# A change to a kernel

A Trainium2 kernel in raw Bass. Each change is traced through the code before it is run; then its result is given, and at the end why.

## The inputs

From the reference program:

~~~python
D_MODEL = 1024
BATCH = 1
SEQ = 256
DEPTH = 2
HEAD_DIM = 64
SWA_HEADS = 6
SWA_KV_HEADS = 2
SWA_WINDOW = 128
SWA_BLOCK = 128
SSD_HEADS = 6
SSD_HEAD_DIM = 64
SSD_D_INNER = SSD_HEADS * SSD_HEAD_DIM
SSD_GROUPS = 2
SSD_STATE = 64
SSD_CONV = 5
SSD_CHUNK = 128
DIFF_HEADS = 4
DIFF_QK_DIM = 32
DIFF_V_DIM = 2 * DIFF_QK_DIM
DIFF_Q_BLOCK = 128
N_ALIBI_HEADS = SWA_HEADS + DIFF_HEADS
A_Q_DIM = SWA_HEADS * HEAD_DIM
A_KV_DIM = SWA_KV_HEADS * HEAD_DIM
SSD_BC_DIM = SSD_GROUPS * SSD_STATE
SSD_CONV_DIM = SSD_D_INNER + 2 * SSD_BC_DIM
SSD_DT_DIM = 2 * SSD_HEADS
DIFF_QK_WIDTH = DIFF_HEADS * 2 * DIFF_QK_DIM
DIFF_V_WIDTH = DIFF_HEADS * DIFF_V_DIM
D_IN = A_Q_DIM + 2 * A_KV_DIM + SSD_D_INNER + SSD_CONV_DIM + SSD_DT_DIM + 2 * DIFF_QK_WIDTH + DIFF_V_WIDTH
D_MIX = A_Q_DIM + SSD_D_INNER + DIFF_V_WIDTH
N_EXPERT_GROUPS = 4
EXPERTS_PER_GROUP = 8
N_EXPERTS = N_EXPERT_GROUPS * EXPERTS_PER_GROUP
EXPERT_TOP_K = 2
D_FF_EXPERT = 512
NORM_EPS = 1e-6
~~~

The reference program's inputs, by name, type and shape:

~~~text
x: float32 [1, 256, 1024]
attn_norm_w: float32 [2, 1024]
w_in: float32 [2, 1024, 2444]
swa_sink: float32 [2, 6]
ssd_conv_w: float32 [2, 5, 640]
ssd_conv_b: float32 [2, 640]
ssd_dt_bias: float32 [2, 2, 6]
ssd_a_log: float32 [2, 2, 6]
ssd_d: float32 [2, 6]
ssd_norm_w: float32 [2, 384]
diff_lambda: float32 [2, 4, 32]
diff_subln_w: float32 [2, 64]
w_out: float32 [2, 1024, 1024]
ffn_norm_w: float32 [2, 1024]
w_router_group: float32 [2, 1024, 4]
b_router_group: float32 [2, 4]
w_router_expert: float32 [2, 1024, 32]
b_router_expert: float32 [2, 32]
w_gate: float32 [2, 32, 1024, 512]
w_up: float32 [2, 32, 1024, 512]
w_down: float32 [2, 32, 512, 1024]
final_norm_w: float32 [1024]
~~~

## The kernel

This version passes the check below. Parts that the changes do not touch are left out, as marked.

~~~python
import math
from contextlib import ExitStack
import concourse.bass as bass
from concourse import mybir
ALU = mybir.AluOpType
ACT = mybir.ActivationFunctionType
AX_X = mybir.AxisListType.X
F32 = mybir.dt.float32
BF16 = mybir.dt.bfloat16
I32 = mybir.dt.int32
P = 128
DEPTH, SEQ, D = 2, 256, 1024
TT = SEQ // P
KC = D // P
EPS = 1e-6
NEG = -1e30
A_H, A_KV, A_D = 6, 2, 64
REP = A_H // A_KV
WINDOW = 128
S_H, S_P, S_N, S_G, TAPS = 6, 64, 64, 2, 5
S_IN = S_H * S_P
S_REP = S_H // S_G
C_H, C_QK, C_V = 4, 32, 64
A_Q, A_K = A_H * A_D, A_KV * A_D
S_CONV = S_IN + 2 * S_G * S_N
CC = S_CONV // P
O_AQ = 0
O_AK = O_AQ + A_Q
O_AV = O_AK + A_K
O_Z = O_AV + A_K
O_XBC = O_Z + S_IN
O_DT = O_XBC + S_CONV
O_CQ = O_DT + 2 * S_H
O_CK = O_CQ + 2 * C_H * C_QK
O_CV = O_CK + 2 * C_H * C_QK
D_IN = O_CV + C_H * C_V
D_MIX = A_Q + S_IN + C_H * C_V
MC = D_MIX // P
SLOPE = [2.0 ** (-8.0 * (i + 1) / (A_H + C_H)) for i in range(A_H + C_H)]
A_SCALE, C_SCALE = A_D ** -0.5, C_QK ** -0.5
W_IN_PIECES = [(O_XBC, 512), (O_XBC + 512, O_CK - O_XBC - 512), (O_AQ, O_AV), (O_AV, O_XBC - O_AV), (O_CK, D_IN - O_CK)]
W_OUT_PIECES = [(0, 512), (512, 512)]
OUT_ROWS = MC // 2
PIECES = len(W_IN_PIECES) + len(W_OUT_PIECES)
PW = 512
NG, EPG = 4, 8
NE = NG * EPG
FF = 512
FC = FF // P
SLOTS = 32
NQ = P // SLOTS
GQ, DQ = FF // NQ, D // NQ
MORE = SEQ // SLOTS - 1
HALF = KC // 2
CHUNK = KC * PW
RING = 8
WEIGHTS = ([("in", n) for n in range(len(W_IN_PIECES))] + [("out", n) for n in range(len(W_OUT_PIECES))]
           + [(part, e) for e in range(NE) for part in ("gate", "up", "down")])
PLACE = {c: n for n, c in enumerate(WEIGHTS)}
K_AN, K_FN, K_CW, K_CB = 0, KC, 2 * KC, 2 * KC + CC * TAPS
NCOL = K_CB + CC
R_SN = 0
R_SL = R_SN + S_IN
R_D = R_SL + C_V
R_DTB = R_D + S_H
R_AL = R_DTB + 2 * S_H
R_SK = R_AL + 2 * S_H
R_LP = R_SK + A_H
R_LI = R_LP + 4 * C_QK
R_RB = R_LI + 2
NROW = R_RB + NG + NE
ORDER = """
    sq xn xT.0 xT.1 xT.2 xT.3 xT.4 xT.5 xT.6 xT.7 par xbc.0 conv.0 silu.0 xbc.1 xbc.2 conv.1 xbc.3 silu.1 conv.2
    conv.3 xbc.4 dt silu.2 conv.4 cq.0 xs.0 cq.1 aq.0 silu.3 dta aq.1 xs.1 lam silu.4 aq.2 cum ak cb.0 xdt cb.1 sc.0
    nm.0 row.0.0 row.0.1 sc.1 vz.0 nm.1 row.1.0 y.0 pT.0 row.1.1 row.2.0 row.2.1 sc.2 y.1 row.3.0 row.3.1 zs.0 sc.3
    pT.1 y.2 nm.2 vz.1 nm.3 y.3 row.4.0 row.4.1 sc.4 row.5.0 zs.1 row.5.1 ck.0 y.4 ck.1 nm.4 sc.5 pT.2 y.5 pT.3 sc.6
    cv nm.5 oa.0 ybn pT.4 pT.5 sc.7 oa.1 yT.0 sc.8 nm.6 yT.1 oa.2 sc.9 sc.10 nm.7 sc.11 pT.6 outA.0 sc.12 pT.7
    outA.1 nm.8 sc.13 od.0 od.1 nm.9 pT.8 outA.2 pT.9 od.2 od.3 ycn outA.3 cT outB.0 outB.1 outB.2
    outB.3 xc2.0 xc2.1 xc2.2 xc2.3 fT.0 fT.1 fT.2 fT.3 sq2 xn2 lg seed route rank hot ov
"""
STEPS = [(name, *map(int, index)) for name, *index in (step.split(".") for step in ORDER.split())]
ON_PE = {"xT", "xbc", "dt", "cq", "aq", "ak", "cum", "xs", "cb", "row", "sc", "y", "vz", "pT", "ck", "cv", "oa", "od",
         "yT", "cT", "outA", "outB", "fT", "lg", "seed", "rank", "ov"}
ON_DVE = {"xc2", "hot", "sq", "xn", "par", "lam", "dt", "dta", "conv", "silu", "cum", "xdt", "row", "sc", "nm", "y", "zs", "ybn", "ycn", "sq2",
          "xn2", "lg", "route", "rank", "ov"}
ON_ACT = {"sq", "xn", "par", "lam", "dta", "silu", "row", "sc", "vz", "zs", "pT", "ck", "cv", "oa", "od", "yT", "cT", "cq",
          "aq", "ak", "xs", "cb", "sq2", "xn2", "route"}
def shared(step):
    return step[0] in ("xT", "xbc", "fT")
def on(engine, step):
    if engine == "pe":
        return step[0] in ON_PE
    if shared(step):
        return (step[1] % 2 == 0) == (engine == "act")
    return step[0] in (ON_DVE if engine == "dve" else ON_ACT)
COUNT = {e: {} for e in ("pe", "act", "dve")}
for _e in COUNT:
    for _s in STEPS:
        if on(_e, _s):
            COUNT[_e][_s] = len(COUNT[_e]) + 1
FREED_BY = [("xbc", 3), ("cq", 1), ("ak",), ("vz", 1), ("cv",), ("outA", NQ - 1), ("outB", NQ - 1)]
PE_STEPS = list(COUNT["pe"])
FIRST_OUT = PE_STEPS.index(("outA", 0))
BANK, HELD = {}, {}
_last, _n = {}, 0
for _i, _s in enumerate(PE_STEPS):
    if _s[0] == "seed":
        continue
    if _s[0] in ("outA", "outB"):
        BANK[_s] = _s[1]
    elif _s[0] == "ov":
        BANK[_s] = 7
    else:
        BANK[_s] = _n % 8 if _i < FIRST_OUT else 4 + _n % 4
        _n += 1
    if BANK[_s] in _last and _s[0] != "outB":
        HELD[_s] = _last[BANK[_s]]
    _last[BANK[_s]] = _s
def reader(step):
    if shared(step):
        return "act" if step[1] % 2 == 0 else "dve"
    return "dve" if step[0] in ("dt", "cum", "sc", "y", "lg", "rank", "ov") else "act"
def build_encoder(nc, x_in, cols, rows, w_in, w_out, w_router, w_gate, w_up, w_down, final_w, out):
    with ExitStack() as ctx:
        def sem(name):
            return ctx.enter_context(nc.semaphore(name))
        base = [-(-nc.sbuf_base // 64) * 64]
        def sb(name, shape, dt=F32, at=None):
            size = math.prod(shape[1:]) * (2 if dt == BF16 else 4)
            here = at[0] if at is not None else base[0]
            t = nc.alloc_sbuf_tensor_at(name, shape, dt, offset=here)
            (at if at is not None else base)[0] = here + -(-size // 64) * 64
            return t
        x = sb("x", [P, TT, D])
        ring = sb("ring", [P, RING, CHUNK])
        wr = sb("wr", [P, KC, NG + NE])
        colp = sb("colp", [P, NCOL])
        fnk = sb("fnk", [P, KC])
        rowp = sb("rowp", [P, NROW])
        ident = sb("ident", [P, P])
        identb = sb("identb", [P, P], BF16)
        upto = sb("upto", [P, P])
        since = sb("since", [P, P])
        before = sb("before", [P, P])
        ones = sb("ones", [P, P])
        smask = sb("smask", [P, 2, P], BF16)
        dist = sb("dist", [P, TT * P + P])
        distw = sb("distw", [P, TT * P + P])
        iota = sb("iota", [P, SEQ + SLOTS])
        tie = sb("tie", [P, NE])
        prior = sb("prior", [1, 2])
        more = sb("more", [1, 2 * NE + 1], I32)
        arena = base[0]
        m = [arena]
        xn = sb("xn", [P, TT, D], at=m)
        q = [arena]
        xdt = sb("xdt", [P, 2, TT, S_IN], at=q)
# ... lines 158 to 163 left out
        ckT = sb("ckT", [P, 2, SEQ], at=m)
        q = [m[0]]
        PAD = SEQ + TAPS - 1
        xpad = sb("xpad", [P, CC, PAD], at=m)
        yb = sb("yb", [P, TT, S_IN], at=q)
        yc = sb("yc", [P, TT, C_H * C_V], at=q)
        q = [m[0]]
        xc = sb("xc", [P, CC, SEQ], at=m)
        E = [sb(f"E{i}", [P, 3, P], at=q) for i in range(2)]
        vz = sb("vz", [P, TT, PW], at=m)
        cv = sb("cv", [P, TT, C_H * C_V], at=m)
        pbuf = [sb("pbuf0", [P, TT, SEQ], at=m), sb("pbuf1", [P, TT, SEQ], at=m), pbuf2]
        ptb = [sb(f"ptb{i}", [P, TT, SEQ], at=m) for i in range(2)]
        xtok = sb("xtok", [P, TT, S_IN], at=m)
        CBs = sb("CBs", [P, S_G, TT, SEQ], at=m)
        tmp = sb("tmp", [P, S_IN], at=m)
        st = sb("st", [P, 32], at=m)
        dts = sb("dts", [P, TT, 2 * S_H], at=m)
        dta = sb("dta", [P, TT, 2 * S_H], at=m)
        sp = sb("sp", [P, 4, TT * 2 * S_H], at=m)
        cum = sb("cum", [P, TT, 3, 2 * S_H], at=m)
        den = sb("den", [P, 14, TT], at=m)
        nmx = sb("nmx", [P, 3, 14, TT], at=m)
        aneg = sb("aneg", [P, 2 * S_H], at=m)
        taps = sb("taps", [P, CC * (TAPS + 1)], at=m)
        nsink = sb("nsink", [P, A_H], at=m)
        lam = sb("lam", [P, 4], at=m)
# ... lines 191 to 205 left out
        R = sb("R", [P, TT, NE], at=m2)
        W = sb("W", [P, TT, NE], at=m2)
# ... lines 208 to 227 left out
        ps = [ctx.enter_context(nc.psum_tensor(f"ps{i}", [P, 512], F32)) for i in range(8)]
        b_prep, b_gate, b_places, b_y = ps[4], ps[5], ps[6], ps[7]
        done = {e: sem(f"{e}_step_done") for e in ("pe", "act", "dve")}
        consts_ready, x_loaded, params_ready = sem("consts_ready"), sem("x_loaded"), sem("params_ready")
        more_cleared, ident_ready = sem("more_cleared"), sem("ident_ready")
        landed = [sem(f"landed{i}") for i in range(RING)]
        names = ("prep_ready", "gather_mm", "xg_ready", "places_mm", "places_copied", "hidden_mm", "tanh_ready", "actT_ready",
                 "down_mm", "y_copied", "combined")
        M = {n: sem(n) for n in names}
        V = {n: sem("extra_" + n) for n in names}
        sums_read_dve, sums_read_act = sem("sums_read_dve"), sem("sums_read_act")
        final_act, final_dve, fw_loaded, stored = sem("final_act"), sem("final_dve"), sem("fw_loaded"), sem("stored")
        NCONST = 21
        def nth(li, who, *steps):
            return li * len(COUNT[who]) + max(COUNT[who][step] for step in steps)
        def chunk(li, part, n):
            c = li * len(WEIGHTS) + PLACE[part, n]
            return c % RING, landed[c % RING], 16 * (c // RING + 1)
        def gate_half(li, e):
            return int(chunk(li, "gate", e)[0] > chunk(li, "up", e)[0]) * GQ
        def passes_before(eng, e):
            return eng.value_load(more[0:1, NE + e:NE + e + 1], min_val=0, max_val=DEPTH * 2 * SEQ // SLOTS)
        def extra_passes(eng, e):
            return eng.value_load(more[0:1, e:e + 1], min_val=0, max_val=MORE)
        block = ctx.enter_context(nc.Block())
        @block.sync
        def _(sp_):
# ... lines 255 to 271 left out
            def wait_freed(li, part, n):
                if part in ("in", "out"):
                    step = FREED_BY[n if part == "in" else len(W_IN_PIECES) + n]
                    sp_.wait_ge(done["pe"], nth(li, "pe", step))
                else:
                    sp_.wait_ge(M["down_mm" if part == "down" else "hidden_mm"], li * NE + n + 1)
            def load_params(li):
                sp_.dma_start(colp[:, :], cols[li, :, :]).then_inc(params_ready, 16)
                sp_.dma_start(rowp[:, :], rows[li, :].partition_broadcast(P)).then_inc(params_ready, 16)
                sp_.dma_start(wr[:, :, :], w_router[li, :, :].rearrange("(k p) n -> p k n", p=P)).then_inc(params_ready, 16)
                for b in range(KC):
                    sp_.dma_start(fnk[b::KC, :], cols[li, :, K_FN + b:K_FN + b + 1].rearrange("(k a) o -> a (k o)", k=KC),
                                  allow_slow_non_contiguous=True
                                  ).then_inc(params_ready, 16)
# ... lines 286 to 305 left out
        def _(pool):
            g = nc.gpsimd
            n = [0]
            def put(ins):
                n[0] += 1
                ins.then_inc(consts_ready, 1)
            def sync():
                pool.wait_ge(consts_ready, n[0])
            g.memset(more[:, :], 0).then_inc(more_cleared, 1)
            g.memset(ident[:, :], 0.0).then_inc(ident_ready, 1)
            pool.wait_ge(ident_ready, 1)
            g.affine_select(out=ident[:, :], in_=ident[:, :], compare_op=ALU.not_equal, fill=1.0, base=0,
                            pattern=[[-1, P]], channel_multiplier=1).then_inc(ident_ready, 1)
            for t in (upto, since, before, ones):
                put(g.memset(t[:, :], 1.0))
            put(g.memset(smask[:, :, :], 0.0))
            put(g.memset(prior[:, :], 0.0))
            put(g.iota(dist[:, :], pattern=[[-1, TT * P + P]], base=P, channel_multiplier=1,
                       allow_small_or_imprecise_dtypes=True))
            put(g.iota(iota[:, :], pattern=[[1, SEQ + SLOTS]], base=0, channel_multiplier=0,
                       allow_small_or_imprecise_dtypes=True))
            put(g.iota(tie[:, :], pattern=[[-1, NE]], base=64, channel_multiplier=0,
# ... lines 328 to 337 left out
            put(g.affine_select(out=smask[:, 0, :], in_=smask[:, 0, :], compare_op=ALU.is_ge, fill=NEG, base=0,
                                pattern=row, channel_multiplier=-1))
            put(g.affine_select(out=smask[:, 1, :], in_=smask[:, 1, :], compare_op=ALU.is_ge, fill=NEG, base=0,
                                pattern=back, channel_multiplier=1))
            put(g.tensor_scalar(distw[:, :], dist[:, :], -1.0, None, ALU.mult))
            sync()
            pool.wait_ge(ident_ready, 2)
            put(g.tensor_copy(identb[:, :], ident[:, :]))
            wide, ediw = [[-1, TT * P + P]], [[1, TT * P + P]]
            put(g.affine_select(out=distw[:, :], in_=distw[:, :], compare_op=ALU.is_ge, fill=0.0, base=P,
                                pattern=wide, channel_multiplier=1))
            put(g.affine_select(out=dist[:, :], in_=dist[:, :], compare_op=ALU.is_ge, fill=0.0, base=-P,
                                pattern=ediw, channel_multiplier=-1))
            sync()
# ... lines 352 to 360 left out
        def _(pe):
            mm, tr = nc.tensor.matmul, nc.tensor.transpose
            pe.wait_ge(ident_ready, 2)
            def gather(S, picks):
                for t in range(TT):
                    for j in range(NQ):
                        last = mm(b_prep[j * SLOTS:(j + 1) * SLOTS, 0:DQ], picks[:, t, :], xh[:, t, j * DQ:(j + 1) * DQ],
                                  start=(t == 0), stop=(t == TT - 1))
                last.then_inc(S["gather_mm"], 1)
            def places(S, weighted):
                for t in range(TT):
                    last = tr(b_places[:, t * P:(t + 1) * P], weighted[:, t, :], ident[:, :])
                last.then_inc(S["places_mm"], 1)
            def hidden(S, tokens, li, e):
                (a, a_signal, a_count), (b, b_signal, b_count) = chunk(li, "gate", e), chunk(li, "up", e)
                low, high = min(a, b), max(a, b)
                pe.wait_ge(a_signal, a_count)
                pe.wait_ge(b_signal, b_count)
                for k in range(KC):
                    for j in range(NQ):
                        o = k * FF + j * GQ
                        last = mm(b_gate[j * SLOTS:(j + 1) * SLOTS, 0:2 * GQ], tokens[:, k, :],
                                  ring[:, low:high + 1:high - low, o:o + GQ], start=(k == 0), stop=(k == KC - 1))
                last.then_inc(S["hidden_mm"], 1)
            def down(S, li, e):
                slot, signal, count = chunk(li, "down", e)
                pe.wait_ge(signal, count)
                for c in range(FC):
                    for j in range(NQ):
                        o = c * D + j * DQ
                        last = mm(b_y[j * SLOTS:(j + 1) * SLOTS, 0:DQ], actT[:, c * SLOTS:(c + 1) * SLOTS],
                                  ring[:, slot, o:o + DQ], start=(c == 0), stop=(c == FC - 1))
                last.then_inc(S["down_mm"], 1)
            def combine(S, places_, y):
                for t in range(TT):
                    for j in range(NQ):
                        r = slice(j * SLOTS, (j + 1) * SLOTS)
                        last = mm(ps[j][:, t * DQ:(t + 1) * DQ], places_[r, t, :], y[r, :],
                                  start=False, stop=False, skip_group_check=True)
                last.then_inc(S["combined"], 1)
            for li in range(DEPTH):
                def piece(n):
                    part = ("in", n) if n < len(W_IN_PIECES) else ("out", n - len(W_IN_PIECES))
                    slot, signal, count = chunk(li, *part)
                    pe.wait_ge(signal, count)
                    if part[0] == "out":
                        return ring[:, slot, :].rearrange("p (c n) -> p c n", c=OUT_ROWS)
                    return ring[:, slot, 0:KC * W_IN_PIECES[n][1]].rearrange("p (k n) -> p k n", k=KC)
                for s in STEPS:
                    if not on("pe", s):
                        continue
                    kind = s[0]
                    bank = ps[BANK[s]] if s in BANK else None
                    if s in HELD:
                        held = HELD[s]
                        pe.wait_ge(done[reader(held)], nth(li, reader(held), held))
                    if kind == "xT":
                        if s[1] == 0:
                            pe.wait_ge(done["act"], nth(li, "act", ("xn",)))
                            pe.wait_ge(done["dve"], nth(li, "dve", ("xn",)))
                        for t in range(TT):
                            last = tr(bank[:, t * P:(t + 1) * P], xn[:, t, s[1] * P:(s[1] + 1) * P], ident[:, :])
                    elif kind in ("xbc", "cq", "aq", "ak", "ck"):
                        if s == ("xbc", 0):
                            w = piece(0)
                            pe.wait_ge(done["act"], nth(li, "act", ("xT", KC - 2)))
                            pe.wait_ge(done["dve"], nth(li, "dve", ("xT", KC - 1)))
                        elif s == ("xbc", 4):
                            w = piece(1)
# ... lines 430 to 464 left out
                    elif kind == "cum":
                        pe.wait_ge(consts_ready, NCONST)
                        pe.wait_ge(done["dve"], nth(li, "dve", ("dta",)))
                        for t in range(TT):
                            o = t * 4 * S_H
                            mm(bank[:, o:o + S_H], upto[:, :], dta[:, t, 0:S_H], start=True, stop=True)
                            mm(bank[:, o + S_H:o + 2 * S_H], since[:, :], dta[:, t, S_H:], start=True, stop=True)
                            last = mm(bank[:, o + 2 * S_H:o + 4 * S_H], ones[:, :], dta[:, t, :], start=True, stop=True)
                    elif kind == "xs":
                        pe.wait_ge(done["dve"], nth(li, "dve", ("silu", 2)))
                        t = s[1]
                        for c in range(S_IN // P):
                            last = tr(bank[:, c * P:(c + 1) * P], xc[:, c, t * P:(t + 1) * P], ident[:, :])
                    elif kind == "cb":
                        pe.wait_ge(done["dve"], nth(li, "dve", ("silu", 4)))
                        r = slice(s[1] * S_N, (s[1] + 1) * S_N)
                        for t in range(TT):
                            last = mm(bank[:, t * SEQ:(t + 1) * SEQ], xc[r, 3, t * P:(t + 1) * P], xc[r, 4, :],
                                      start=True, stop=True)
                    elif kind == "row":
                        _, h, d = s
                        tri = (upto, since)[d]
                        c = d * S_H + h
                        pe.wait_ge(done["dve"], nth(li, "dve", ("cum",)))
                        for o, t, masked in ((0, 0, True), (1, 1 - d, False), (2, 1, True)):
                            last = mm(bank[:, o * P:(o + 1) * P], dta[:, t, c:c + 1].broadcast_to([P, P]), tri[:, :],
                                      start=True, stop=not masked)
                            if masked:
                                last = mm(bank[:, o * P:(o + 1) * P], identb[:, :], smask[:, d, :], start=False, stop=True)
                    elif kind == "y":
                        h = s[1]
                        pe.wait_ge(done["dve"], nth(li, "dve", ("row", h, 1), ("xdt",)))
                        hs = slice(h * S_P, (h + 1) * S_P)
                        f, b = E[0], E[1]
                        for t, terms in ((0, ((f, 0, 0), (b, 0, 0), (b, 1, 1))), (1, ((f, 2, 1), (b, 2, 1), (f, 1, 0)))):
# ... lines 500 to 502 left out
                    elif kind == "sc":
                        u = s[1]
                        if u < A_H:
                            if u == 0:
                                pe.wait_ge(done["act"], nth(li, "act", ("ak",)))
                            r = slice((u // REP) * A_D, (u // REP + 1) * A_D)
                            ql, kr = aqT[r, u % REP, :], akT[r, :]
                        else:
                            h, mq = (u - A_H) // 2, (u - A_H) % 2
                            pe.wait_ge(done["act"], nth(li, "act", ("ck", h // 2)))
                            o = (2 * (h % 2) + mq) * C_QK
                            ql, kr = cqT[o:o + C_QK, h // 2, :], ckT[o:o + C_QK, h // 2, :]
                        for t in range(TT):
                            last = mm(bank[:, t * SEQ:(t + 1) * SEQ], ql[:, t * P:(t + 1) * P], kr, start=True, stop=True)
                    elif kind == "pT":
                        h = s[1]
                        pe.wait_ge(done["dve"], nth(li, "dve", ("nm", h)))
                        pb = pbuf[(h if h < A_H else A_H + 2 * (h - A_H)) % 3]
                        for kc in range(TT):
# ... lines 522 to 524 left out
                    elif kind == "oa":
                        c = s[1]
                        pe.wait_ge(done["act"], nth(li, "act", ("pT", 2 * c + 1)))
                        for half in range(2):
                            h = 2 * c + half
# ... lines 530 to 533 left out
                    elif kind == "od":
                        h = s[1]
                        pe.wait_ge(done["act"], nth(li, "act", ("pT", A_H + h)))
                        for t in range(TT):
                            for kc in range(TT):
# ... lines 539 to 640 left out
        def _(act):
            A = nc.scalar.activation
            act.wait_ge(x_loaded, 16)
            def act_tanh(S, li, e, n):
                act.wait_ge(S["hidden_mm"], n)
                o = gate_half(li, e)
                A(th[:, :], b_gate[:, o:o + GQ], ACT.Tanh, scale=0.5).then_inc(S["tanh_ready"], 1)
            def y_copy(S, y, n):
                act.wait_ge(S["down_mm"], n)
                A(y[:, :], b_y[:, 0:DQ], ACT.Copy).then_inc(S["y_copied"], 1)
            def places_copy(S, to, n):
                act.wait_ge(S["places_mm"], n)
                A(to[:, :, :].rearrange("p t c -> p (t c)"), b_places[:, 0:SEQ], ACT.Copy).then_inc(S["places_copied"], 1)
            for li in range(DEPTH):
                if li > 0:
                    act.wait_ge(sums_read_dve, li)
                for s in STEPS:
# ... lines 658 to 669 left out
                    elif kind == "xn":
                        act.wait_ge(done["dve"], nth(li, "dve", ("sq",)))
                        last = A(xn[:, 0, :], x[:, 0, :], ACT.Copy, scale=st[:, 2:3])
                    elif kind == "xn2":
                        act.wait_ge(done["dve"], nth(li, "dve", ("sq2",)))
                        A(fnw[:, :], colp[:, K_FN:K_FN + KC], ACT.Copy)
                        act.wait_ge(done["pe"], nth(li, "pe", ("fT", KC // 2 - 1)))
# ... lines 677 to 680 left out
                    elif kind == "lam":
                        act.wait_ge(done["dve"], nth(li, "dve", ("par",)))
                        last = A(lam[:, 2:4], lam[:, 0:2], ACT.Exp)
                    elif kind == "dta":
                        act.wait_ge(done["dve"], nth(li, "dve", ("dt",)))
                        last = A(sp[:, 2, :], sp[:, 1, :], ACT.Exp)
                    elif kind == "xT":
# ... lines 688 to 692 left out
                    elif kind == "silu":
                        act.wait_ge(done["dve"], nth(li, "dve", ("conv", s[1])))
                        if s[1] > 0:
                            act.wait_ge(done["dve"], nth(li, "dve", ("silu", s[1] - 1)))
                        last = A(tmp[:, 0:SEQ], xc[:, s[1], :], ACT.Tanh)
                    elif kind == "cq":
# ... lines 699 to 710 left out
                        last = A(vz[:, s[1], :], bank[:, :], ACT.Copy)
                    elif kind == "cv":
                        last = A(cv[:, :, :].rearrange("p t n -> p (t n)"), bank[:, :], ACT.Copy)
                    elif kind == "zs":
                        act.wait_ge(done["dve"], nth(li, "dve", ("silu", 4))) if s[1] == 0 else act.wait_ge(done["dve"], nth(li, "dve", ("zs", 0)))
                        last = A(tmp[:, :], vz[:, s[1], A_K:], ACT.Tanh, scale=0.5)
                    elif kind == "row":
                        _, h, d = s
                        c = d * S_H + h
                        act.wait_ge(done["dve"], nth(li, "dve", ("cum",)))
                        if h == 0 and d == 0:
                            act.wait_ge(done["pe"], nth(li, "pe", ("xs", 1)))
                        if h > 0:
                            act.wait_ge(done["pe"], nth(li, "pe", ("y", h - 1)))
                        A(E[d][:, 0, :], bank[:, 0:P], ACT.Exp, bias=cum[:, 0, 0, c:c + 1])
                        A(E[d][:, 1, :], bank[:, P:2 * P], ACT.Exp, bias=cum[:, d, 2, c:c + 1])
                        last = A(E[d][:, 2, :], bank[:, 2 * P:3 * P], ACT.Exp, bias=cum[:, 1, 0, c:c + 1])
                    elif kind == "sc":
                        u = s[1]
                        act.wait_ge(done["dve"], nth(li, "dve", ("sc", u)))
                        pb = pbuf[u % 3]
                        for t in range(TT):
                            last = A(pb[:, t, :], pb[:, t, :], ACT.Exp, bias=nmx[:, 1, u, t:t + 1],
# ... lines 734 to 736 left out
                    elif kind == "pT":
                        h = s[1]
                        if h >= 2:
                            if h < A_H:
                                act.wait_ge(done["pe"], nth(li, "pe", ("oa", h // 2 - 1)))
                            elif h < A_H + 2:
                                act.wait_ge(done["pe"], nth(li, "pe", ("oa", 2)))
                            else:
                                act.wait_ge(done["pe"], nth(li, "pe", ("od", h - A_H - 2)))
                        last = A(ptb[h % 2][:, :, :].rearrange("p a b -> p (a b)"), bank[:, :], ACT.Copy)
                    elif kind == "oa":
                        act.wait_ge(done["pe"], nth(li, "pe", ("cv",)))
                        last = A(mixT[:, s[1], :], bank[:, 0:SEQ], ACT.Copy)
                    elif kind == "od":
# ... lines 751 to 767 left out
                places_copy(M, PwT[0], first + 1)
                act.wait_ge(done["dve"], nth(li, "dve", ("ov",)))
                for e in range(NE):
                    n = first + e + 1
# ... lines 772 to 791 left out
        def _(dve):
# ... lines 793 to 810 left out
            def prep(picks, weighted, rank0, e, S):
                both = [P, TT, SLOTS]
                v.tensor_tensor(picks[:, :, :], rank0.unsqueeze(1).broadcast_to(both),
                                R[:, :, e:e + 1].broadcast_to(both), ALU.is_equal).then_inc(S["prep_ready"], 1)
                dve.drain()
                four = [P, TT, NQ, SLOTS]
                return v.tensor_tensor(weighted[:, :, :].rearrange("p t (j s) -> p t j s", j=NQ),
                                       picks[:, :, :].unsqueeze(2).broadcast_to(four),
                                       W[:, :, e:e + 1].unsqueeze(3).broadcast_to(four), ALU.mult).then_inc(S["prep_ready"], 1)
            def activate(S, li, e, n):
                dve.wait_ge(S["tanh_ready"], n)
                o = gate_half(li, e)
                v.scalar_tensor_tensor(gu[:, :], th[:, :], 1.0, b_gate[:, o:o + GQ], ALU.add, ALU.mult)
                dve.drain()
                v.scalar_tensor_tensor(actv[:, :], gu[:, :], 0.5, b_gate[:, GQ - o:2 * GQ - o], ALU.mult, ALU.mult)
                dve.drain()
                v.transpose(actT[:, :].rearrange("p (c s) -> p c s", c=FC), actv[:, :].rearrange("p (q c) -> p c q", c=FC)
                            ).then_inc(S["actT_ready"], 1)
            def tokens_ready(S, to, n):
                dve.wait_ge(S["gather_mm"], n)
                v.transpose(xraw[:, :, :], b_prep[:, 0:DQ].rearrange("p (q k) -> p k q", k=KC))
                dve.drain()
                v.tensor_tensor(to[:, :, :], xraw[:, :, :], fnw[:, :].unsqueeze(2).broadcast_to([P, KC, SLOTS]), ALU.mult
                                ).then_inc(S["xg_ready"], 1)
            for li in range(DEPTH):
                if li > 0:
                    dve.wait_ge(sums_read_act, li)
                for s in STEPS:
# ... lines 839 to 845 left out
                    if kind == "sq":
                        v.scalar_tensor_tensor(xn[:, 0, :], x[:, 0, :], 1.0, x[:, 0, :], ALU.mult, ALU.mult,
                                               accum_out=st[:, 0:1])
                        dve.wait_ge(done["act"], nth(li, "act", ("sq",)))
                        last = rsqrt(st, TT, 1.0 / D)
                    elif kind == "sq2":
                        v.scalar_tensor_tensor(squares[:, 1, :], xh[:, 1, :], 1.0, xh[:, 1, :], ALU.mult, ALU.mult,
                                               accum_out=st2[:, 1:2])
                        dve.wait_ge(done["act"], nth(li, "act", ("sq2",)))
                        last = rsqrt(st2, TT, 1.0 / D)
                    elif kind == "xn2":
                        dve.wait_ge(done["pe"], nth(li, "pe", ("fT", KC // 2 - 1)))
                        last = v.tensor_scalar(xh[:, 0, :], xh[:, 0, :], st2[:, 2:3], None, ALU.mult)
                    elif kind == "xc2":
                        j = s[1]
                        cs = slice(j * DQ, (j + 1) * DQ)
                        dve.wait_ge(done["pe"], nth(li, "pe", ("outB", j)))
                        last = v.tensor_tensor(xh[:, :, cs], ps[j][:, :].rearrange("p (t c) -> p t c", t=TT), x[:, :, cs], ALU.add)
                    elif kind == "xn":
# ... lines 865 to 868 left out
                        last = v.tensor_scalar(hT[:, s[1], :], bank[:, 0:SEQ], colp[:, K_AN + s[1]:K_AN + s[1] + 1], None, ALU.mult)
                    elif kind == "par":
                        dve.wait_ge(consts_ready, NCONST)
                        dve.wait_ge(done["act"], nth(li, "act", ("par",)))
                        v.tensor_scalar(taps[:, :], colp[:, K_CW:NCOL], 0.5, None, ALU.mult)
                        v.tensor_scalar(nsink[:, :], rowp[:, R_SK:R_SK + A_H], -1.0, None, ALU.mult)
                        v.memset(xpad[:, :, 0:TAPS // 2], 0.0)
                        v.memset(xpad[:, :, TAPS // 2 + SEQ:], 0.0)
                        v.tensor_scalar(slw[:, :], rowp[:, R_SL:R_SL + C_V], rowp[:, R_LI + 1:R_LI + 2], None, ALU.mult)
                        lp = rowp[:, R_LP:R_LP + 4 * C_QK].rearrange("p (a b d) -> p a b d", a=2, b=2)
                        v.tensor_tensor(lpt[:, :, :], lp[:, :, 0, :], lp[:, :, 1, :], ALU.mult)
                        dve.drain()
                        v.tensor_scalar(aneg[:, :], aneg[:, :], -1.0, None, ALU.mult)
# ... lines 882 to 893 left out
                    elif kind == "conv":
                        c = s[1]
                        dve.wait_ge(done["act" if c % 2 == 0 else "dve"], nth(li, "act" if c % 2 == 0 else "dve", ("xbc", c)))
                        k, kb = c * TAPS, CC * TAPS + c
                        v.tensor_scalar(xc[:, c, :], xpad[:, c, 0:SEQ], taps[:, k:k + 1], taps[:, kb:kb + 1], ALU.mult, ALU.add)
# ... lines 899 to 910 left out
                    elif kind == "lam":
                        dve.wait_ge(done["act"], nth(li, "act", ("lam",)))
                        last = v.tensor_scalar(lam[:, 0:1], lam[:, 3:4], lam[:, 2:3], rowp[:, R_LI:R_LI + 1],
                                    ALU.subtract, ALU.subtract)
                    elif kind == "dta":
                        dve.wait_ge(done["act"], nth(li, "act", ("dta",)))
                        n = 2 * S_H
                        z, a, u, c = (sp[:, i, :] for i in range(4))
# ... lines 919 to 931 left out
                        v.scalar_tensor_tensor(c, c, 1.0, u, ALU.add, ALU.mult)
                        dve.drain()
                        v.tensor_scalar(z, z, 0.0, None, ALU.max)
                        dve.drain()
                        v.scalar_tensor_tensor(dts[:, :, :].rearrange("p t n -> p (t n)"), c, 2.0, z, ALU.mult, ALU.add)
                        dve.drain()
                        last = v.tensor_tensor(dta[:, :, :], dts[:, :, :],
                                               aneg[:, :].unsqueeze(1).broadcast_to([P, TT, n]), ALU.mult)
                    elif kind == "cum":
                        n = 2 * S_H
                        src = bank[:, 0:TT * 2 * n].rearrange("p (t k n) -> p t k n", t=TT, k=2)
                        v.tensor_scalar(cum[:, :, 0, :], src[:, :, 0, :], -1.0, None, ALU.mult)
                        v.tensor_copy(cum[:, :, 1, :], src[:, :, 1, :])
                        dve.drain()
                        last = v.tensor_tensor(cum[:, :, 2, :], cum[:, :, 1, :], cum[:, :, 0, :], ALU.add)
                    elif kind == "xdt":
                        dve.wait_ge(done["act"], nth(li, "act", ("xs", 1)))
                        for d in range(2):
                            for t in range(TT):
                                last = v.tensor_tensor(
                                    xdt[:, d, t, :].rearrange("p (h i) -> p h i", h=S_H),
                                    xtok[:, t, :].rearrange("p (h i) -> p h i", h=S_H),
                                    dts[:, t, d * S_H:(d + 1) * S_H].unsqueeze(2).broadcast_to([P, S_H, S_P]), ALU.mult)
                    elif kind == "row":
                        dve.wait_ge(done["act"], nth(li, "act", s))
                        _, h, d = s
                        g = h // S_REP
                        if h == 0 and d == 0:
                            dve.wait_ge(done["act"], nth(li, "act", ("cb", 1)))
                        e, cb = E[d], CBs[:, g, :, :]
                        ef = e[:, :, :].rearrange("p b t -> p (b t)")
# ... lines 963 to 973 left out
                    elif kind == "sc":
                        u = s[1]
                        if u >= 3:
                            w = u - 3
                            if w < A_H:
                                dve.wait_ge(done["pe"], nth(li, "pe", ("pT", w)))
                            elif (w - A_H) % 2 == 0:
                                dve.wait_ge(done["pe"], nth(li, "pe", ("pT", A_H + (w - A_H) // 2)))
                        pb = pbuf[u % 3]
                        table, slope = ((distw, SLOPE[u] / A_SCALE) if u < A_H
# ... lines 984 to 997 left out
                    elif kind == "nm":
                        h = s[1]
                        if h < A_H:
                            u = h
                            dve.wait_ge(done["act"], nth(li, "act", ("sc", u)))
                            v.tensor_tensor(den[:, u, :], den[:, u, :], nmx[:, 2, u, :], ALU.add)
                            dve.drain()
# ... lines 1005 to 1056 left out
                        def first_of(one_hot, vals, top, score, key, k):
                            dve.drain()
                            v.tensor_tensor(score, vals, top.unsqueeze(2).broadcast_to([P, TT, k]), ALU.is_equal)
                            dve.drain()
                            v.tensor_tensor(score, score, tie[:, 0:k].unsqueeze(1).broadcast_to([P, TT, k]), ALU.mult)
                            dve.drain()
                            v.reduce_max(key, score, AX_X)
                            dve.drain()
                            return v.tensor_tensor(one_hot, score, key.unsqueeze(2).broadcast_to([P, TT, k]), ALU.is_equal)
# ... lines 1066 to 1154 left out
def kernel(**inputs):
# ... lines 1156 to 1164 left out
    lam = np.array([[li, 1.0 - li] for li in lambda_init], dtype=np.float32)
    flat = lambda v: v.reshape(DEPTH, -1)
    rows = np.concatenate([a["ssd_norm_w"], a["diff_subln_w"], a["ssd_d"], flat(a["ssd_dt_bias"]), flat(a["ssd_a_log"]),
                           a["swa_sink"], flat(a["diff_lambda"]), lam, a["b_router_group"], a["b_router_expert"]], axis=1)
    router = np.concatenate([a["w_router_group"], a["w_router_expert"]], axis=2)
    w_in = a["w_in"]
    aq = w_in[:, :, O_AQ:O_AK].reshape(DEPTH, D, A_KV, REP, A_D).transpose(0, 1, 3, 2, 4).reshape(DEPTH, D, A_Q)
# ... lines 1172 to 1176 left out
    for name, v in given.items():
        v = np.ascontiguousarray(v)
        arrays[f"in_{name}"] = v
        args.append(nc.dram_tensor(f"in_{name}", v.shape, mybir.dt.from_np(v.dtype), kind="ExternalInput").ap())
    args.append(nc.dram_tensor("out", (1, SEQ, D), F32, kind="ExternalOutput").ap())
# ... lines 1182 to 1184 left out
~~~

## The check

Each version is built for the chip and then run in the instruction-level simulator with its race detector on. The run must end, and the outputs must be finite and agree with the reference within bounds. A version can fail by a data race, a semaphore race, a deadlock, NaN or inf, wrong values, a read of memory that it has not written, or a refusal by the build. The simulator fills memory that was never written with NaN and refuses most reads of bytes that still belong to an earlier tile. The race detector takes semaphore waits and drains, with what follows from them, as order. Queue order serves between TensorE's matmuls and transposes, except in the row-tile case below; on another engine it does not order a compute instruction's write after an earlier compute instruction's read, whatever the distance. It also counts as data races, when nothing orders them, two engines on one PSUM bank and 32-partition quadrant, reads included; two matmuls from different row tiles of one tiling mode into one bank and quadrant; and two Pool instructions in which different Q7 cores both read or both write the same 16 partitions, the cores being counted from each operand's start partition. A wait on an engine's compute instruction covers its earlier compute instructions. Most reads of SBUF or PSUM bytes last written under another tensor's name are refused, padding included.

## Change 1, to the kernel above

~~~diff
--- before.py
+++ after.py
@@ -59,6 +59,7 @@
 PLACE = {c: n for n, c in enumerate(WEIGHTS)}
 K_AN, K_FN, K_CW, K_CB = 0, KC, 2 * KC, 2 * KC + CC * TAPS
 NCOL = K_CB + CC
+ROWS = 32 + 2 * S_H
 R_SN = 0
 R_SL = R_SN + S_IN
 R_D = R_SL + C_V
@@ -71,19 +72,19 @@
 NROW = R_RB + NG + NE
 ORDER = """
     sq xn xT.0 xT.1 xT.2 xT.3 xT.4 xT.5 xT.6 xT.7 par xbc.0 conv.0 silu.0 xbc.1 xbc.2 conv.1 xbc.3 silu.1 conv.2
-    conv.3 xbc.4 dt silu.2 conv.4 cq.0 xs.0 cq.1 aq.0 silu.3 dta aq.1 xs.1 lam silu.4 aq.2 cum ak cb.0 xdt cb.1 sc.0
-    nm.0 row.0.0 row.0.1 sc.1 vz.0 nm.1 row.1.0 y.0 pT.0 row.1.1 row.2.0 row.2.1 sc.2 y.1 row.3.0 row.3.1 zs.0 sc.3
-    pT.1 y.2 nm.2 vz.1 nm.3 y.3 row.4.0 row.4.1 sc.4 row.5.0 zs.1 row.5.1 ck.0 y.4 ck.1 nm.4 sc.5 pT.2 y.5 pT.3 sc.6
+    conv.3 xbc.4 dt silu.2 conv.4 cq.0 xs.0 cq.1 aq.0 silu.3 dta aq.1 xs.1 lam silu.4 aq.2 cum cumT ak cb.0 xdt cb.1 sc.0
+    nm.0 rows.0 seg.0.0 seg.0.1 row.0.0 row.0.1 sc.1 vz.0 nm.1 y.0 pT.0 seg.1.0 seg.1.1 row.1.0 row.1.1 rows.1 sc.2 y.1 seg.2.0 seg.2.1 row.2.0 row.2.1 seg.3.0 seg.3.1 row.3.0 row.3.1 zs.0 sc.3
+    pT.1 y.2 nm.2 vz.1 nm.3 y.3 rows.2 seg.4.0 seg.4.1 row.4.0 row.4.1 sc.4 y.4 zs.1 seg.5.0 seg.5.1 row.5.0 row.5.1 ck.0 ck.1 nm.4 sc.5 pT.2 y.5 pT.3 sc.6
     cv nm.5 oa.0 ybn pT.4 pT.5 sc.7 oa.1 yT.0 sc.8 nm.6 yT.1 oa.2 sc.9 sc.10 nm.7 sc.11 pT.6 outA.0 sc.12 pT.7
     outA.1 nm.8 sc.13 od.0 od.1 nm.9 pT.8 outA.2 pT.9 od.2 od.3 ycn outA.3 cT outB.0 outB.1 outB.2
     outB.3 xc2.0 xc2.1 xc2.2 xc2.3 fT.0 fT.1 fT.2 fT.3 sq2 xn2 lg seed route rank hot ov
 """
 STEPS = [(name, *map(int, index)) for name, *index in (step.split(".") for step in ORDER.split())]
-ON_PE = {"xT", "xbc", "dt", "cq", "aq", "ak", "cum", "xs", "cb", "row", "sc", "y", "vz", "pT", "ck", "cv", "oa", "od",
+ON_PE = {"xT", "xbc", "dt", "cq", "aq", "ak", "cum", "xs", "cb", "cumT", "rows", "sc", "y", "vz", "pT", "ck", "cv", "oa", "od",
          "yT", "cT", "outA", "outB", "fT", "lg", "seed", "rank", "ov"}
-ON_DVE = {"xc2", "hot", "sq", "xn", "par", "lam", "dt", "dta", "conv", "silu", "cum", "xdt", "row", "sc", "nm", "y", "zs", "ybn", "ycn", "sq2",
+ON_DVE = {"xc2", "hot", "sq", "xn", "par", "lam", "dt", "dta", "conv", "silu", "cum", "xdt", "seg", "row", "sc", "nm", "y", "zs", "ybn", "ycn", "sq2",
           "xn2", "lg", "route", "rank", "ov"}
-ON_ACT = {"sq", "xn", "par", "lam", "dta", "silu", "row", "sc", "vz", "zs", "pT", "ck", "cv", "oa", "od", "yT", "cT", "cq",
+ON_ACT = {"sq", "xn", "par", "lam", "dta", "cumT", "silu", "row", "sc", "vz", "zs", "pT", "ck", "cv", "oa", "od", "yT", "cT", "cq",
           "aq", "ak", "xs", "cb", "sq2", "xn2", "route"}
 def shared(step):
     return step[0] in ("xT", "xbc", "fT")
@@ -99,27 +100,33 @@
         if on(_e, _s):
             COUNT[_e][_s] = len(COUNT[_e]) + 1
 FREED_BY = [("xbc", 3), ("cq", 1), ("ak",), ("vz", 1), ("cv",), ("outA", NQ - 1), ("outB", NQ - 1)]
-PE_STEPS = list(COUNT["pe"])
-FIRST_OUT = PE_STEPS.index(("outA", 0))
-BANK, HELD = {}, {}
-_last, _n = {}, 0
-for _i, _s in enumerate(PE_STEPS):
-    if _s[0] == "seed":
-        continue
-    if _s[0] in ("outA", "outB"):
-        BANK[_s] = _s[1]
-    elif _s[0] == "ov":
-        BANK[_s] = 7
-    else:
-        BANK[_s] = _n % 8 if _i < FIRST_OUT else 4 + _n % 4
-        _n += 1
-    if BANK[_s] in _last and _s[0] != "outB":
-        HELD[_s] = _last[BANK[_s]]
-    _last[BANK[_s]] = _s
 def reader(step):
     if shared(step):
         return "act" if step[1] % 2 == 0 else "dve"
     return "dve" if step[0] in ("dt", "cum", "sc", "y", "lg", "rank", "ov") else "act"
+PE_STEPS = list(COUNT["pe"])
+FIRST_OUT = PE_STEPS.index(("outA", 0))
+AT = {step: i for i, step in enumerate(STEPS)}
+def tenants(step):
+    if step[0] == "rows":
+        return [("row", h, 1) for h in (2 * step[1], 2 * step[1] + 1)]
+    return [step]
+BANK, HELD = {}, {}
+_held_by = {}
+for _i, _s in enumerate(PE_STEPS):
+    if _s[0] == "seed":
+        continue
+    for _t in tenants(_s):
+        if _s[0] in ("outA", "outB"):
+            _b = _s[1]
+        elif _s[0] == "ov":
+            _b = 7
+        else:
+            _b = min(range(0 if _i < FIRST_OUT else 4, 8), key=lambda k: (AT[_held_by[k]] if k in _held_by else -1, k))
+        BANK[_t] = _b
+        if _b in _held_by and _s[0] != "outB":
+            HELD.setdefault(_s, []).append(_held_by[_b])
+        _held_by[_b] = _t
 def build_encoder(nc, x_in, cols, rows, w_in, w_out, w_router, w_gate, w_up, w_down, final_w, out):
     with ExitStack() as ctx:
         def sem(name):
@@ -138,12 +145,11 @@
         fnk = sb("fnk", [P, KC])
         rowp = sb("rowp", [P, NROW])
         ident = sb("ident", [P, P])
-        identb = sb("identb", [P, P], BF16)
         upto = sb("upto", [P, P])
         since = sb("since", [P, P])
         before = sb("before", [P, P])
         ones = sb("ones", [P, P])
-        smask = sb("smask", [P, 2, P], BF16)
+        smask = sb("smask", [P, 2, P])
         dist = sb("dist", [P, TT * P + P])
         distw = sb("distw", [P, TT * P + P])
         iota = sb("iota", [P, SEQ + SLOTS])
@@ -167,6 +173,7 @@
         xpad = sb("xpad", [P, CC, PAD], at=m)
         yb = sb("yb", [P, TT, S_IN], at=q)
         yc = sb("yc", [P, TT, C_H * C_V], at=q)
+        cumT = yc
         q = [m[0]]
         xc = sb("xc", [P, CC, SEQ], at=m)
         E = [sb(f"E{i}", [P, 3, P], at=q) for i in range(2)]
@@ -179,7 +186,7 @@
         tmp = sb("tmp", [P, S_IN], at=m)
         st = sb("st", [P, 32], at=m)
         dts = sb("dts", [P, TT, 2 * S_H], at=m)
-        dta = sb("dta", [P, TT, 2 * S_H], at=m)
+        dta = sb("dta", [P, TT, ROWS], at=m)
         sp = sb("sp", [P, 4, TT * 2 * S_H], at=m)
         cum = sb("cum", [P, TT, 3, 2 * S_H], at=m)
         den = sb("den", [P, 14, TT], at=m)
@@ -237,7 +244,7 @@
         V = {n: sem("extra_" + n) for n in names}
         sums_read_dve, sums_read_act = sem("sums_read_dve"), sem("sums_read_act")
         final_act, final_dve, fw_loaded, stored = sem("final_act"), sem("final_dve"), sem("fw_loaded"), sem("stored")
-        NCONST = 21
+        NCONST = 20
         def nth(li, who, *steps):
             return li * len(COUNT[who]) + max(COUNT[who][step] for step in steps)
         def chunk(li, part, n):
@@ -318,7 +325,7 @@
                             pattern=[[-1, P]], channel_multiplier=1).then_inc(ident_ready, 1)
             for t in (upto, since, before, ones):
                 put(g.memset(t[:, :], 1.0))
-            put(g.memset(smask[:, :, :], 0.0))
+            put(g.memset(smask[:, :, :], -NEG))
             put(g.memset(prior[:, :], 0.0))
             put(g.iota(dist[:, :], pattern=[[-1, TT * P + P]], base=P, channel_multiplier=1,
                        allow_small_or_imprecise_dtypes=True))
@@ -341,8 +348,6 @@
                                 pattern=back, channel_multiplier=1))
             put(g.tensor_scalar(distw[:, :], dist[:, :], -1.0, None, ALU.mult))
             sync()
-            pool.wait_ge(ident_ready, 2)
-            put(g.tensor_copy(identb[:, :], ident[:, :]))
             wide, ediw = [[-1, TT * P + P]], [[1, TT * P + P]]
             put(g.affine_select(out=distw[:, :], in_=distw[:, :], compare_op=ALU.is_ge, fill=0.0, base=P,
                                 pattern=wide, channel_multiplier=1))
@@ -411,8 +416,7 @@
                         continue
                     kind = s[0]
                     bank = ps[BANK[s]] if s in BANK else None
-                    if s in HELD:
-                        held = HELD[s]
+                    for held in HELD.get(s, ()):
                         pe.wait_ge(done[reader(held)], nth(li, reader(held), held))
                     if kind == "xT":
                         if s[1] == 0:
@@ -468,8 +472,8 @@
                         for t in range(TT):
                             o = t * 4 * S_H
                             mm(bank[:, o:o + S_H], upto[:, :], dta[:, t, 0:S_H], start=True, stop=True)
-                            mm(bank[:, o + S_H:o + 2 * S_H], since[:, :], dta[:, t, S_H:], start=True, stop=True)
-                            last = mm(bank[:, o + 2 * S_H:o + 4 * S_H], ones[:, :], dta[:, t, :], start=True, stop=True)
+                            mm(bank[:, o + S_H:o + 2 * S_H], since[:, :], dta[:, t, S_H:2 * S_H], start=True, stop=True)
+                            last = mm(bank[:, o + 2 * S_H:o + 4 * S_H], ones[:, :], dta[:, t, 0:2 * S_H], start=True, stop=True)
                     elif kind == "xs":
                         pe.wait_ge(done["dve"], nth(li, "dve", ("silu", 2)))
                         t = s[1]
@@ -481,16 +485,21 @@
                         for t in range(TT):
                             last = mm(bank[:, t * SEQ:(t + 1) * SEQ], xc[r, 3, t * P:(t + 1) * P], xc[r, 4, :],
                                       start=True, stop=True)
-                    elif kind == "row":
-                        _, h, d = s
-                        tri = (upto, since)[d]
-                        c = d * S_H + h
-                        pe.wait_ge(done["dve"], nth(li, "dve", ("cum",)))
-                        for o, t, masked in ((0, 0, True), (1, 1 - d, False), (2, 1, True)):
-                            last = mm(bank[:, o * P:(o + 1) * P], dta[:, t, c:c + 1].broadcast_to([P, P]), tri[:, :],
-                                      start=True, stop=not masked)
-                            if masked:
-                                last = mm(bank[:, o * P:(o + 1) * P], identb[:, :], smask[:, d, :], start=False, stop=True)
+                    elif kind == "cumT":
+                        for d, tri in enumerate((upto, since)):
+                            for t in range(TT):
+                                last = mm(bank[0:ROWS, d * SEQ + t * P:d * SEQ + (t + 1) * P], dta[:, t, :], tri[:, :],
+                                          start=True, stop=True)
+                    elif kind == "rows":
+                        if s[1] == 0:
+                            pe.wait_ge(done["act"], nth(li, "act", ("cumT",)))
+                        for d in range(2):
+                            for a in range(2):
+                                h = 2 * s[1] + a
+                                r = slice(32 * a, 32 * a + 2 * S_H)
+                                c = 32 * a + d * S_H + h
+                                last = mm(ps[BANK["row", h, 1]][:, d * SEQ:(d + 1) * SEQ],
+                                          ident[r, c:c + 1].broadcast_to([2 * S_H, P]), cumT[r, d, :], start=True, stop=True)
                     elif kind == "y":
                         h = s[1]
                         pe.wait_ge(done["dve"], nth(li, "dve", ("row", h, 1), ("xdt",)))
@@ -714,17 +723,14 @@
                     elif kind == "zs":
                         act.wait_ge(done["dve"], nth(li, "dve", ("silu", 4))) if s[1] == 0 else act.wait_ge(done["dve"], nth(li, "dve", ("zs", 0)))
                         last = A(tmp[:, :], vz[:, s[1], A_K:], ACT.Tanh, scale=0.5)
+                    elif kind == "cumT":
+                        last = A(cumT[0:ROWS, :, :].rearrange("p d t -> p (d t)"), bank[0:ROWS, :], ACT.Copy)
                     elif kind == "row":
                         _, h, d = s
-                        c = d * S_H + h
-                        act.wait_ge(done["dve"], nth(li, "dve", ("cum",)))
-                        if h == 0 and d == 0:
-                            act.wait_ge(done["pe"], nth(li, "pe", ("xs", 1)))
-                        if h > 0:
-                            act.wait_ge(done["pe"], nth(li, "pe", ("y", h - 1)))
-                        A(E[d][:, 0, :], bank[:, 0:P], ACT.Exp, bias=cum[:, 0, 0, c:c + 1])
-                        A(E[d][:, 1, :], bank[:, P:2 * P], ACT.Exp, bias=cum[:, d, 2, c:c + 1])
-                        last = A(E[d][:, 2, :], bank[:, 2 * P:3 * P], ACT.Exp, bias=cum[:, 1, 0, c:c + 1])
+                        act.wait_ge(done["dve"], nth(li, "dve", ("seg", h, d)))
+                        seg_rows, off = ps[BANK["row", h, 1]], d * SEQ + (1 - d) * P
+                        A(E[d][:, 1, :], seg_rows[:, off:off + P], ACT.Exp, bias=cum[:, d, 2, d * S_H + h:d * S_H + h + 1])
+                        last = A(E[d][:, 0:3:2, :], E[d][:, 0:3:2, :], ACT.Exp)
                     elif kind == "sc":
                         u = s[1]
                         act.wait_ge(done["dve"], nth(li, "dve", ("sc", u)))
@@ -872,6 +878,7 @@
                         dve.wait_ge(done["act"], nth(li, "act", ("par",)))
                         v.tensor_scalar(taps[:, :], colp[:, K_CW:NCOL], 0.5, None, ALU.mult)
                         v.tensor_scalar(nsink[:, :], rowp[:, R_SK:R_SK + A_H], -1.0, None, ALU.mult)
+                        v.memset(dta[:, :, :], 0.0)
                         v.memset(xpad[:, :, 0:TAPS // 2], 0.0)
                         v.memset(xpad[:, :, TAPS // 2 + SEQ:], 0.0)
                         v.tensor_scalar(slw[:, :], rowp[:, R_SL:R_SL + C_V], rowp[:, R_LI + 1:R_LI + 2], None, ALU.mult)
@@ -935,8 +942,9 @@
                         dve.drain()
                         v.scalar_tensor_tensor(dts[:, :, :].rearrange("p t n -> p (t n)"), c, 2.0, z, ALU.mult, ALU.add)
                         dve.drain()
-                        last = v.tensor_tensor(dta[:, :, :], dts[:, :, :],
-                                               aneg[:, :].unsqueeze(1).broadcast_to([P, TT, n]), ALU.mult)
+                        for o in (0, ROWS - n):
+                            last = v.tensor_tensor(dta[:, :, o:o + n], dts[:, :, :],
+                                                   aneg[:, :].unsqueeze(1).broadcast_to([P, TT, n]), ALU.mult)
                     elif kind == "cum":
                         n = 2 * S_H
                         src = bank[:, 0:TT * 2 * n].rearrange("p (t k n) -> p t k n", t=TT, k=2)
@@ -952,6 +960,18 @@
                                     xdt[:, d, t, :].rearrange("p (h i) -> p h i", h=S_H),
                                     xtok[:, t, :].rearrange("p (h i) -> p h i", h=S_H),
                                     dts[:, t, d * S_H:(d + 1) * S_H].unsqueeze(2).broadcast_to([P, S_H, S_P]), ALU.mult)
+                    elif kind == "seg":
+                        _, h, d = s
+                        dve.wait_ge(done["pe"], nth(li, "pe", ("rows", h // 2)))
+                        if (h, d) == (0, 0):
+                            dve.wait_ge(done["pe"], nth(li, "pe", ("xs", 1), ("cb", 1)))
+                        if h > 0:
+                            dve.wait_ge(done["pe"], nth(li, "pe", ("y", h - 1)))
+                        seg_rows, c = ps[BANK["row", h, 1]], d * S_H + h
+                        for t in range(TT):
+                            o = d * SEQ + t * P
+                            last = v.scalar_tensor_tensor(E[d][:, 2 * t, :], seg_rows[:, o:o + P], cum[:, t, 0, c:c + 1],
+                                                          smask[:, d, :], ALU.add, ALU.min)
                     elif kind == "row":
                         dve.wait_ge(done["act"], nth(li, "act", s))
                         _, h, d = s
~~~

### Trace

1. The diff in order.
 - `ROWS = 32 + 12 = 44`.
 - ORDER gains `cumT`, `rows.0..2` and twelve `seg`. `row` leaves PE, `seg` joins DVE, and `cumT` joins PE and ACT.
 - Bank choice becomes least-recent, and HELD holds lists. `rows.k` owns two banks, named `("row",2k,1)` and `("row",2k+1,1)`.
 - `identb` goes and `smask` becomes fp32. `cumT = yc`. `dta` widens to 44 columns. NCONST goes 21 to 20.
 - The smask fill becomes +1e30, and the Pool copy and its ident wait go.
 - PE: `cum` slices change, `row` goes, and `cumT` and `rows` arrive.
 - ACT: a `cumT` copy arrives, and `row` becomes one PSUM Exp plus one in-place Exp.
 - DVE: a `dta` memset in `par`, a doubled `dta` write, and `seg`.

2. Banks, by hand. xT takes 0-7, and the rest cycles until cb.0→0, cb.1→1, sc.0→2, with xs.1 in 3, aq.2 in 4, cum in 5, cumT in 6, ak in 7. rows.0 takes 3 (row 0.1) and 4 (row 1.1). Then sc.1→5, vz.0→6, y.0→7, pT.0→0. rows.1 takes 1 and 2. Next come sc.2→3, y.1→5, sc.3→6, pT.1→7, y.2→0. The two tenants of one `rows` always differ, because the first is stamped with its later row position.

3. Does `seg.3.0`, which waits for `y.2` while preceding it in ORDER, hang? PE reaches y.2 through sc.3 (held vz.0, ACT), pT.1 (held y.0, DVE; needs nm.1) and y.2 (held pT.0, ACT; needs row.2.1). All of these sit before seg.3.0 on their engines. seg.1, seg.2, seg.4 and seg.5 stand after their y in ORDER. sc.2 waits for ACT row.0.1, also earlier. No cycle appears.

4. Constants. One `put` is removed, so 21 becomes 20. smask holds +1e30 where kept and -1e30 elsewhere. `min(row - cum, smask)` then gives the difference or -1e30, whose Exp is 0. DVE waits for NCONST in `par`, before any seg. PE still waits `ident_ready` 2.

5. Space: smask grows 512 B, identb returns 256 B, and dta goes from 128 to 384 B. That is 512 B more in all. The total cannot be formed with lines 158-163 left out.

6. dta. Columns 12..31 are zeroed in `par`, columns 0..11 and 32..43 are written in `dta`, and a drain in `par` lies between. PE `cum` waits for `("dta",)`, and `cumT` follows on PE. What the MoE tiles put at those addresses is left out, so nothing is claimed there.

7. cumT sits on yc, bytes 3072..5120 over xpad's 5200, which includes channels 3 and 4. Could ACT overwrite xpad before conv.4 reads it? The copy needs the PE result, which follows PE's wait for DVE `dta`. ORDER puts conv.4 before dta on DVE, so the overwrite is ordered. The name written is yc and the name read is yc, rows 0..43 only. PE `rows` waits for ACT `cumT`. The later yc writers are in left-out lines.

8. `rows` matmuls: K = 12 at partitions 0..11 (a = 0) and 32..43 (a = 1), so two row tiles. Do both write one bank? Head 0 writes ps[3] and head 1 writes ps[4], then d = 1 repeats with the same pairing. Each bank sees one row tile, and the former holder is waited through the HELD list. Selector: h = 5, d = 1 gives c = 32 + 11 = 43, inside `ident[32:44]`, picking cumT row 43. Columns 256..511 fit the bank.

9. `seg` operands: one PSUM input, one SBUF scalar, one SBUF tensor, which is legal. cum was written by DVE; nm.0 drains before seg.0.0, which closes that read. E0/E1 cover xc channels 0..2 (bytes 0..3072); seg.0.0 waits for xs.1 and cb.1, and later heads wait for `y h-1`, before overwriting E. ACT's in-place Exp over `E[d][:, 0:3:2, :]` waits for the same seg and touches no byte of block 1.

10. Values of block 1: for d = 0, off = 128, giving chunk 1 under upto; for d = 1, off = 256, giving chunk 0 under since. That matches the removed `1 - d`, and the bias is unchanged.

11. Who reads the shared bank at once? Previously each (h, d) had its own bank, read by ACT alone. Now `seg_rows = ps[BANK["row", h, 1]]` serves both directions and both engines. For h = 0 it is ps[3]:
 - DVE seg.0.0 reads columns 0..127 and 128..255.
 - DVE seg.0.1 reads columns 256..511.
 - ACT row.0.0 reads columns 128..255.
 
 ACT row.0.0 waits on `done["dve"], nth(li, "dve", ("seg", h, d))`, that is seg.0.0 only. DVE goes straight on to seg.0.1.

12. Does another wait order seg.0.1 against row.0.0? seg.0.1 waits for PE `("rows", 0)`; its xs/cb and y waits do not apply to h = 0, d = 1. None of these covers ACT row.0.0. The next DVE wait on ACT row stands in DVE `row`, after seg.0.1. In the reverse direction, ACT's printed wait stops one count short of seg.0.1. A generic wait in left-out lines 658-669 could at most name PE for a step's own bank, and PE has produced both directions already in rows.0, so it says nothing of seg.0.1.

13. Disjoint columns do not help. The Trainium skill's PSUM page says that ScalarE and VectorE on one bank and 32-partition quadrant collide even when both only read and their columns are disjoint. Both accesses span all 128 partitions. The same pair recurs for every head: row.2.0 against seg.2.1 in ps[1], and row.5.0 against seg.5.1.

14. Bank release: the next user waits for ACT `("row", h, 1)`, which waited for seg.h.1, so both readers are finished. PE against the readers is closed; only ACT against DVE is open.

15. Weighing: arithmetic, selector, masks, buffer reuse and the waits traced hold up. The open fault is ACT `row.h.0` beside DVE `seg.h.1` on one bank, unordered on any schedule and first met in layer 0 at head 0. The forecast is a data race of the PSUM bank kind, before any value is compared.

Verdict before the run: it fails with a data race (chance of passing: 5 in 100).

### Result

The version failed with a data race.

~~~text
PsumBankConflict: PSUM bank conflict (core 0): DVE READ(ps3) and the earlier Activation READ(ps3) both use PSUM bank 3, partitions 0-31, and nothing orders them: the earlier instruction is Activation instruction #32 and engine DVE is only synchronized with Activation instructions through #31.
Prior Instruction I-13878 : ACT Activation wait:S[dve_step_done]>=27 out=[dt.float32@E0_79_set+128:[[384, 128], [1, 128]]] in=[dt.float32@ps3_set+128:[[512, 128], [1, 128]], dt.float32@cum_94_set+24:[[72, 128], [1, 1]], 1, 0] func=ActivationFunctionType.Exp 
Current Instruction I-17534 : DVE TensorScalarPtr wait:S[pe_step_done]>=28 out=[dt.float32@E1_80_set:[[384, 128], [1, 128]]] in=[dt.float32@ps3_set+256:[[512, 128], [1, 128]], dt.float32@cum_94_set+6:[[72, 128], [1, 1]], dt.float32@smask_60_set+128:[[256, 128], [1, 128]]] op0=AluOpType.add reverse0=False op1=AluOpType.min reverse1=False apply_transpose=False is_tensor_scalar_addr=False is_scalar_tensor_tensor=True is_tensor_tensor_scan=False negate_second_output=False 
~~~

## Trying a fix

Steps 11 and 12 found it. In `ps3`, Activation's `row.0.0` read (`dve_step_done>=27`, the count of `seg.0.0`) is unordered against DVE's `seg.0.1` (`pe_step_done>=28`, `rows.0`). ACT must wait for `("seg", h, 1)`; one line covers every head and keeps the shared bank.

~~~diff
--- before.py
+++ after.py
@@ -728,5 +728,5 @@
                     elif kind == "row":
                         _, h, d = s
-                        act.wait_ge(done["dve"], nth(li, "dve", ("seg", h, d)))
+                        act.wait_ge(done["dve"], nth(li, "dve", ("seg", h, 1)))
                         seg_rows, off = ps[BANK["row", h, 1]], d * SEQ + (1 - d) * P
                         A(E[d][:, 1, :], seg_rows[:, off:off + P], ACT.Exp, bias=cum[:, d, 2, d * S_H + h:d * S_H + h + 1])
~~~

Both DVE readers of a head's bank finish before ACT's first read, and PE reuses the bank only after ACT `row.h.1`. ORDER puts `seg.h.1` before DVE `row.h.0`, which waits for ACT, so no cycle appears. The `y` protection of E follows through `seg`. No count or space total moves. The remaining risk is a hidden fault in the widened `dta`, the `yc` overlay or left-out lines, which the early stop left untested. Chance of passing: 84 in 100.

The patched version passed the check.

In the check the patched version showed no race, deadlock or wrong value; it was not run on a chip. The longer wait cures the fault. It gives up the overlap of ACT `row.h.0` with DVE `seg.h.1`. The in-place Exp touches only E, so it could come first, after `seg.h.d`, with the longer wait placed before the PSUM read; that order was not tried.

## Why change 1 failed

The deciding rule is in the Trainium skill's PSUM page: ScalarE and VectorE reads of one bank and quadrant collide even at disjoint columns. Before the change each `row` step wrote one bank of its own choice, and ACT alone read it for that step. By the same page, an overlap of the two reads on a chip raises an error and mostly returns wrong data (not run).

The trace in hindsight. The forecast was right, by the real cause. Steps 11 to 13 decided it. The recount gives row.0.1 in bank 3 and 512 B of growth. The overlay of step 7 also covers the last 48 bytes of channel 2; conv.2 precedes dta too, so the order found there holds for them. Step 7 set aside the later yc writers and step 6 the MoE tiles, both in left-out lines; the patched version's pass shows no fault there in the check. Step 12 reasoned about unprinted ACT waits, and the first result settles its doubt: nothing left out orders the pair.

To carry over. When a change lets a second engine access a PSUM bank that one engine read alone, list each engine's accesses to that bank in queue order and find the waits that order every cross-engine pair that shares a 32-partition quadrant, reads against reads and disjoint columns included.
